# A change to a kernel

A Trainium2 kernel in raw Bass. Each change is traced through the code before it is run; then its result is given, and at the end why.

## The inputs

From the reference program:

~~~python
D_MODEL = 1024
BATCH = 1
SEQ = 512
DEPTH = 2
N_GROUPS = 4
GROUP = D_MODEL // N_GROUPS
CHUNK = 64
HGRN_HEADS = 4
GLA_HEADS = 4
GLA_KEY = GROUP // (2 * GLA_HEADS)
GLA_GATE_RANK = 16
GLA_GATE_NORM = 16.0
RWKV_HEADS = 4
RWKV_HEAD = GROUP // RWKV_HEADS
RWKV_DECAY_RANK = 64
RWKV_A_RANK = 64
RWKV_V_RANK = 32
RWKV_GATE_RANK = 160
RWKV_LNX_EPS = 64e-5
RET_HEADS = 4
RET_KEY = GROUP // RET_HEADS
ROPE_BASE = 10000.0
HGRN_COLS = (GROUP, GROUP, GROUP, GROUP)
GLA_COLS = (GLA_HEADS * GLA_KEY, GLA_HEADS * GLA_KEY, GROUP, GLA_GATE_RANK, GROUP)
RWKV_COLS = (GROUP, GROUP, GROUP, RWKV_DECAY_RANK, RWKV_A_RANK, RWKV_GATE_RANK)
RET_COLS = (GROUP, GROUP, GROUP, GROUP)
MIXER_COLS = (sum(HGRN_COLS), sum(GLA_COLS), sum(RWKV_COLS), sum(RET_COLS))
IN_COLS = sum(MIXER_COLS)
FFN_DENSE = 2816
N_EXPERTS = 8
TOP_K = 2
FFN_EXPERT = 1408
N_DENSE = (DEPTH + 1) // 2
N_MOE = DEPTH // 2
DN_ALPHA = (2.0 * DEPTH) ** 0.25
DN_BETA = (8.0 * DEPTH) ** -0.25
DEPTH_2 = 1
def setup_inputs(seed=0):
    out = dict(first_inputs(seed))
    for name, value in second_inputs(seed + 1).items():
        if name != "x":
            out[name + "_2"] = value
    return out
def setup_inputs(seed=0):
    import zlib
    import numpy as np
    out = dict(_drawn_inputs(seed))
    spreads = {}
    factors = {'hgrn_lb_logits': 2.89,
     'hgrn_norm_g': 21.505,
     'gla_gate_b': 3.937,
     'gla_norm_g': 18.705,
     'rwkv_w2': 3.565,
     'rwkv_a0': 3.14,
     'rwkv_k_k': 8.0,
     'rwkv_k_a': 5.276,
     'rwkv_r_k': 4.347,
     'rwkv_lnx_g': 28.781,
     'rwkv_lnx_b': 8.0,
     'rwkv_v0': 61.192,
     'conv_b_2': 2.984,
     'b_rg_2': 40.306,
     'b_ig_2': 22.272,
     'sinks_2': 4.179,
     'ffn2_post_g_2': 3.734,
     'rwkv_v1': 8.0,
     'rwkv_v2': 8.0}
    for name, (base, spread) in spreads.items():
        noise = np.random.default_rng([zlib.crc32(name.encode()), seed]).standard_normal(out[name].shape)
        drawn = base * np.exp(spread * noise) if base else spread * noise
        out[name] = jnp.asarray(drawn.astype(out[name].dtype))
    for name, factor in factors.items():
        out[name] = (out[name] * factor).astype(out[name].dtype)
    return out
~~~

## The kernel

This version passes the check below. Parts that the changes do not touch are left out, as marked.

~~~python
import numpy as np
import concourse.bass as bass
from concourse import mybir
F32 = mybir.dt.float32
I32 = mybir.dt.int32
U32 = mybir.dt.uint32
ACT = mybir.ActivationFunctionType
ALU = mybir.AluOpType
AX = mybir.AxisListType
P = 128
SEQ = 512
D = 1024
TT = SEQ // P
DT = D // P
HALF = 512
GROUP = 256
NHEAD = 4
HD = 64
# ... lines 19 to 21 left out
N_EXPERTS = 8
ALPHA = 4.0 ** 0.25
LN_EPS = 1e-5
# ... lines 25 to 32 left out
IN_PIECES = [[(1808, 256)], [(2064, 256)], [(2320, 256)], [(2576, 256)], [(2832, 32), (1536, 96)],
             [(0, 256)], [(256, 256)], [(1024, 256)], [(2864, 256)], [(3120, 256)],
             [(512, 512, 0)], [(512, 512, 4)], [(1280, 256, 0), (1552, 256, 0)], [(1280, 256, 4), (1552, 256, 4)], [(3376, 512, 0)], [(3376, 512, 4)]]
IN_UNITS = [two_tiles(RR), two_tiles(RK), two_tiles(RV), two_tiles(RWA), [("F", LOW, 0, 128)],
            two_tiles(HQ), two_tiles(HF), two_tiles(GQ), two_tiles(RQ), two_tiles(RKK)] + [[(kind, 512 * i, 0, 512)] for i in range(3) for kind in "AB"]
PW = 256
k_tiles = lambda piece: (piece[0][2], DT // 2) if len(piece[0]) > 2 else (0, DT)
PRAW, PSPL = 2, 3
NFT = 19
L2X, L2G, L2Q, L2K = 0, 4, 8, 12
# ... lines 43 to 49 stand in the diff
TOKW = 1536
PAR = {}
for _name, _n in (("lb0", 2), ("lb1", 2), ("gate_b", 1), ("mu", 9), ("w0", 2), ("a0", 2), ("k_k", 2), ("k_a", 2), ("r_k", 2), ("v0", 2)):
    PAR[_name] = (sum(n for _, n in PAR.values()), _n)
# ... lines 54 to 56 left out
LASTING = ("moe_", "ffn_gate_up_loaded", "w_piece_loaded")
ROT0 = 20480
SCR = 38912
FT0 = 23040
TOK0 = FT0 + NFT * SEQ
HT0 = TOK0 + TT * TOKW
ARENA = 44672
WSP0 = 2 * DT * SEQ
assert TOK0 + TT * TOKW == SCR and WSP0 + PSPL * 2 * DT * PW <= FT0 - D and HT0 + PRAW * DT * PW <= ARENA
FRING = 3
XR0 = 0
HID0 = XR0 + 2 * DT * SEQ
GRAW0 = HID0 + 2 * FU * SEQ
GSPL0 = GRAW0 + FRING * 2 * D
# ... lines 71 to 87 left out
SVN = NBLK * N_EXPERTS + 8
IOTA0 = SVW0 + TT * SVN
NBI0 = IOTA0 + CAP
SLOT_TMP = NBI0 + 8
DRING = 6
DLEAD = 4
# ... lines 94 to 99 stand in the diff
    CF[_name] = (sum(n for _, n in CF.values()), _n)
NCF = sum(n for _, n in CF.values())
LVT = 0
DIAG = LEVELS
# ... lines 104 to 121 left out
    def up(self, n=1, times=1):
        self.sent += n * times
        return self.sem, n
    def at(self, n):
        return self.sem, self.base + n
# ... lines 127 to 133 left out
    def link(self, ins):
        self(ins)
        self.wait()
# ... lines 137 to 139 left out
        self.dve = Steps(k.nc.vector, k.sig("dve_steps"))
        self.act = Steps(k.nc.scalar, k.sig("act_steps"))
    def sig(self, name):
        return self.k.sig(f"{self.name}_{name}")
class Early:
    def __init__(self, k, load, loaded, n, raw, split):
        self.k, self.nc, self.load, self.loaded, self.n, self.raw, self.split = k, k.nc, load, loaded, n, raw, split
    def sp_load(self):
        self.load(self.nc.sync)
    def act_round(self):
# ... lines 150 to 157 stand in the diff
        self.O, self.SQ, self.gate, self.out, self.eps, self.gain, self.add, self.center = O, SQ, gate, out, eps, gain, add, center
        SM, N = self.k.SM, TT * NHEAD
        self.mean, self.var = SM[:, small:small + N], SM[:, small + N:small + 2 * N]
        flat = lambda x: x.rearrange("p t n -> p (t n)").rearrange("p (n e) -> p n e", e=HD)
        self.o3, self.sq3 = flat(O), flat(SQ)
        self.squared, self.var_ready, self.root_ready = (self.sig(n) for n in ("outputs_squared", "head_variance_ready", "head_root_ready"))
        if center:
            self.centred = self.sig("outputs_centred")
    def per_head(self, x):
        return x.unsqueeze(2).broadcast_to([P, TT * NHEAD, HD])
    def dve_centre(self):
# ... lines 169 to 172 left out
        nc.vector.tensor_tensor(self.o3, self.o3, self.per_head(self.mean), ALU.subtract).then_inc(*self.centred.up())
    def act_square(self):
        nc = self.nc
        if self.center:
            nc.scalar.wait_ge(*self.centred.at(1))
# ... lines 178 to 180 left out
    def dve_variance(self):
# ... lines 182 to 184 left out
        nc.vector.tensor_scalar(self.var, self.var, 1.0 / HD, self.eps, ALU.mult, ALU.add).then_inc(*self.var_ready.up())
    def act_root(self):
        self.nc.scalar.wait_ge(*self.var_ready.at(1))
        self.nc.scalar.activation(self.var, self.var, ACT.Sqrt).then_inc(*self.root_ready.up())
    def dve_scale(self):
        nc, s = self.nc, self.dve
        nc.vector.wait_ge(*self.root_ready.at(1))
# ... lines 192 to 204 left out
        self.W, self.N = self.T * SEQ, self.hpt * HD
        self.V, self.DEC, self.VD = V, DEC, VD
        self.KT = KT.rearrange("p (c n) -> p c n", c=TT - 1)
        self.S = k.area(G_S, 2048)
        self.Z = [k.area(o, GROUP) for o in Z]
        self.turned, self.kt_ready, self.out_mm, self.o_ready, self.z_mm, self.z_ready, self.gate_ready = (self.sig(n) for n in (
            "keys_and_diagonal_products", "keys_and_diagonal_ready", "output_products", "outputs_ready", "state_products", "state_ready", "output_gate_ready"))
# ... lines 212 to 214 left out
        nc, PS = self.nc, self.k.PS
# ... lines 216 to 219 left out
                mm = nc.tensor.transpose(PS[:, o:o + P], self.K[:, j * SEQ + c * P:j * SEQ + (c + 1) * P], self.k.cf("ident"))
# ... lines 221 to 240 left out
        nc, PS, N = self.nc, self.k.PS, self.N
# ... lines 242 to 276 left out
class Decay(Linear):
    def decay(self, l, q, key, D, op, before, Q, prod):
        k = self.k
        self.l, self.q, self.K, self.D, self.op, self.before = l, q, key, D, op, before
# ... lines 281 to 284 left out
        self.cleared, self.prod_ready, self.tree, self.qk, self.mms, self.taken, self.corners, self.vd_ready, self.q_ready, self.f_ready, self.d_ready = (
            self.sig(n) for n in ("scores_cleared", "bare_products_ready", "block_decays_ready", "decayed_qk_ready", "score_products", "scores_taken",
                                  "corners_taken", "diagonal_values_ready", "queries_ready", "forget_ready", "decays_ready"))
# ... lines 288 to 292 left out
    def at(self, l):
        return G_PS + (l % 2) * 1024
# ... lines 295 to 339 left out
        nc, PS, h = self.nc, self.k.PS, 1 << l
# ... lines 341 to 360 left out
        block = self.D[l].rearrange("p (m u) -> p m u", u=2)
# ... lines 362 to 380 left out
    def act_take(self, l):
# ... lines 382 to 385 left out
        S = self.S.rearrange("p (n i) -> p n i", i=P)
        src = self.k.PS[:, self.at(l):self.at(l) + 1024].rearrange("p (n b s) -> p n b s", n=16, s=h)
        for b in range(64 // h):
            rows = slice(2 * b * h, (2 * b + 1) * h)
# ... lines 390 to 398 left out
        nc, PS = self.nc, self.k.PS
# ... lines 400 to 411 left out
class Hgrn(Decay):
    def __init__(self, k, l, before):
# ... lines 414 to 417 left out
        at = [G_D + 1024 - (2048 >> i) for i in range(1, LEVELS)]
        D = [f] + [k.area(at[i], 512 >> i) for i in range(LEVELS - 1)] + [dec]
# ... lines 420 to 464 left out
class Gla(Decay):
    def __init__(self, k, l, before):
        super().__init__(k, "gla")
        at = [G_D + 1024 - (1024 >> i) for i in range(LEVELS + 1)]
        D = [k.area(at[i], 512 >> i) for i in range(LEVELS + 1)]
# ... lines 470 to 475 left out
        self.loaded, self.gate_mm, self.biased, self.softplus, self.gate_open = (self.sig(n) for n in (
            "w2_loaded", "gate_product", "gate_biased", "softplus_done", "gate_open"))
    def sp_load(self):
        self.nc.sync.dma_start(self.w2, self.k.ap["gla_gate_w2"][self.l]).then_inc(*self.loaded.up(16))
# ... lines 480 to 494 left out
        s.link(nc.scalar.activation(self.g, self.g, ACT.Exp, scale=-1.0))
# ... lines 496 to 526 left out
        self.loaded, self.swapped, self.cosines, self.rotated, self.mms, self.kd_ready, self.s_ready = (self.sig(n) for n in (
            "tables_loaded", "rotary_swapped", "cosine_parts_ready", "rotary_ready", "score_products", "decayed_keys_ready", "scores_ready"))
# ... lines 529 to 531 left out
    def sp_load(self):
        sp, k = self.nc.sync, self.k
        sp.dma_start(self.sn, k.rotary[0]).then_inc(*self.loaded.up(16))
        sp.dma_start(self.cs, k.rotary[1]).then_inc(*self.loaded.up(16))
        sp.dma_start(self.tab, k.ap["ret_c"]).then_inc(*self.loaded.up(16))
# ... lines 537 to 614 left out
    def bank(self, b, n=HALF):
        return self.k.PS[:, R_PS + b * HALF:R_PS + b * HALF + n]
# ... lines 617 to 624 left out
        if (eng is nc.scalar or eng is nc.vector) and p in (4, 5) or eng is nc.tensor and p == 6:
# ... lines 626 to 673 left out
    def sp_load(self):
        sp, ap, l, n = self.nc.sync, self.k.ap, self.l, self.loaded
        sp.dma_start(self.w2a2[0:64, :], ap["rwkv_w2"][l]).then_inc(*n.up(16))
        sp.dma_start(self.w2a2[64:128, :], ap["rwkv_a2"][l]).then_inc(*n.up(16))
        if l > 0:
            sp.dma_start(self.v1, ap["rwkv_v1"][l - 1].rearrange("(a p) n -> p a n", p=P)).then_inc(*n.up(16))
            sp.dma_start(self.v2, ap["rwkv_v2"][l - 1]).then_inc(*n.up(16))
# ... lines 681 to 756 left out
                mm = nc.tensor.transpose(self.bank(2 + j)[:, c * P:(c + 1) * P], heads, self.k.cf("ident"))
# ... lines 758 to 838 left out
        self.PT, self.Y = self.r, self.v.rearrange("p (t n) -> p t n", n=GROUP)
# ... lines 840 to 854 left out
    def bank(self, b, n=HALF):
        return self.k.PS[:, R_PS + b * HALF:R_PS + b * HALF + n]
# ... lines 857 to 863 left out
        sp, ap, l, n = self.nc.sync, self.k.ap, self.l, self.g2_loaded
# ... lines 865 to 877 left out
        a, b, _, _ = self.pairs[i]
# ... lines 879 to 890 left out
        _, _, out, m = self.pairs[i]
# ... lines 892 to 903 left out
                mm = nc.tensor.transpose(self.k.PS[:, o:o + P], self.turns[i][:, j * SEQ + c * P:j * SEQ + (c + 1) * P], self.k.cf("ident"))
# ... lines 905 to 941 left out
                mm = nc.tensor.transpose(self.bank(h)[:, c * P:(c + 1) * P], self.U[:, h, c, :], self.k.cf("ident"))
# ... lines 943 to 981 left out
        nc, PS = self.nc, self.k.PS
# ... lines 983 to 990 left out
        nc, PS = self.nc, self.k.PS
# ... lines 992 to 1007 left out
        nc, PS = self.nc, self.k.PS
# ... lines 1009 to 1027 left out
        _, BT, KT, VT = self.tokens
# ... lines 1029 to 1075 left out
        nc, PS = self.nc, self.k.PS
# ... lines 1077 to 1095 left out
class Lru(Part):
# ... lines 1097 to 1114 left out
    def sp_load(self):
        sp = self.nc.sync
        sp.wait_ge(*self.zeroed.at(2))
        for w, name in ((self.Wr, "w_rg_2"), (self.Wi, "w_ig_2")):
            src = self.k.ap[name][0].rearrange("(j b) i o -> b i j o", b=2)
            for b in range(2):
                a = slice(b * HD, (b + 1) * HD)
                sp.dma_start(w[a, :, a], src[b]).then_inc(*self.loaded.up(16))
# ... lines 1123 to 1158 left out
        s.link(nc.scalar.activation(self.ls, self.ls, ACT.Exp, scale=-1.0))
# ... lines 1160 to 1248 left out
class Attention(Part):
# ... lines 1250 to 1255 left out
        self.S = [k.area(14336 + 1024 * i, HG, 256) for i in range(2)]
# ... lines 1257 to 1260 left out
        (self.loaded, self.mms, self.p_in, self.p_out, self.turned, self.pt_ready, self.o_mm, self.o_ready, self.sq, self.var_ready, self.root, self.y_mm, self.hi, self.lo) = (
            self.sig(n) for n in (
                "tables_loaded", "score_products", "softmax_ready", "softmax_exped", "probabilities_turned", "probabilities_ready", "output_products", "outputs_ready",
                "squares_summed", "variance_ready", "root_ready", "outputs_turned", "outputs_hi_ready", "outputs_lo_ready"))
# ... lines 1265 to 1272 left out
    def sp_load(self):
        sp, ap = self.nc.sync, self.k.ap
        sp.dma_start(self.MA, ap["window"]).then_inc(*self.loaded.up(16))
        sp.dma_start(self.snk, ap["rows"][13, 0:QH].partition_broadcast(P)).then_inc(*self.loaded.up(16))
# ... lines 1277 to 1293 left out
                mm = nc.tensor.transpose(self.k.PS[:, o:o + P], self.S[u % 2][:, self.slot(h), b * P:(b + 1) * P], self.k.cf("ident"))
# ... lines 1295 to 1367 left out
                mm = nc.tensor.transpose(self.k.bank(4 + j)[:, t * P:(t + 1) * P], self.O[:, t, j * P:(j + 1) * P], self.k.cf("ident"))
            mm.then_inc(*self.y_mm.up())
    def act_hi(self):
        nc = self.nc
        for j in range(4):
            nc.scalar.wait_ge(*self.y_mm.at(j + 1))
            nc.scalar.activation(self.k.XR[:, 0, 4 + j, :], self.k.bank(4 + j), ACT.Copy, scale=self.k.PAR[:, G_OUT + 4 + j:G_OUT + 5 + j]).then_inc(*self.hi.up())
    def dve_lo(self):
        nc = self.nc
        for j in range(4):
            nc.vector.wait_ge(*self.hi.at(j + 1))
            nc.vector.scalar_tensor_tensor(self.k.XR[:, 1, 4 + j, :], self.k.bank(4 + j), self.k.PAR[:, G_OUT + 4 + j:G_OUT + 5 + j],
                                           self.k.XR[:, 0, 4 + j, :].bitcast(F32), ALU.mult, ALU.subtract).then_inc(*self.lo.up())
    def dve_variance(self):
        nc = self.nc
        nc.vector.wait_ge(*self.sq.at(TT))
        nc.vector.tensor_scalar(self.ra, self.ra, 1.0 / 512, RMS_EPS, ALU.mult, ALU.add).then_inc(*self.var_ready.up())
    def act_root(self):
        self.nc.scalar.wait_ge(*self.var_ready.at(1))
        self.nc.scalar.activation(self.ra, self.ra, ACT.Sqrt).then_inc(*self.root.up())
# ... lines 1388 to 1390 left out
class Kernel:
    def __init__(self, nc, ap):
# ... lines 1393 to 1398 left out
        def place(name, n, at=None, dt=F32):
            off = self.placed if at is None else at + self.arena_at
            if at is None:
                self.placed += (n + 7) // 8 * 8
            return nc.alloc_sbuf_tensor_at(name, [P, n], dt, offset=base + 4 * off)[:, :]
        self.H = place("h_tok", TT * D).rearrange("p (t d) -> p t d", d=D)
        self.B = place("keep", 4096)
        self.CF = place("const_sb", NCF)
        self.PAR = place("par_sb", 2 * NPAR + 12)
        self.SM = place("small", P)
        self.arena_at = self.placed
        self.A = place("arena", ARENA)
        self.HT = self.A[:, HT0:HT0 + DT * SEQ].rearrange("p (k t) -> p k t", t=SEQ)
        self.XR = place("x_split", 2 * DT * SEQ, XR0, F32R).rearrange("p (s k t) -> p s k t", s=2, t=SEQ)
        self.HID = place("hidden_split", 2 * FU * SEQ, HID0, F32R).rearrange("p (s f t) -> p s f t", s=2, t=SEQ)
# ... lines 1414 to 1419 stand in the diff
        self.RANKS = self.area(ROW_TMP + 2 * TT + 384, TT, 8)
        self.SVW = self.A[:, SVW0:IOTA0].rearrange("p (t n) -> p t n", n=SVN)
        self.IOTA = self.A[:, IOTA0:NBI0]
        self.NBI = self.A[:, NBI0:NBI0 + 1].bitcast(I32)
        self.GRAW = self.A[:, GRAW0:GSPL0].rearrange("p (r n) -> p r n", r=FRING)
        self.DRAW = self.A[:, DRAW0:DSPL0].rearrange("p (r n) -> p r n", r=FRING)
        self.TMP = self.A[:, TMP0:TMP0 + 2 * SEQ].rearrange("p (r t) -> p r t", t=SEQ)
        self.PS = nc.alloc_psum_tensor("psum", [P, 8 * HALF], F32)
# ... lines 1428 to 1432 left out
    def sig(self, name):
        if name not in self.counts:
            if name not in self.spare and (self.made < MOST_SIGNALS or name.startswith(LASTING)):
                self.spare[name], self.made = Signal(self.nc, f"{name}_{self.made}"), self.made + 1
            self.counts[name] = self.spare.pop(name if name in self.spare else next(iter(self.spare)))
        return self.counts[name]
    def close(self):
        for name, s in list(self.counts.items()):
            s.base, s.sent = s.base + s.sent, 0
            if not name.startswith(LASTING):
                self.spare[name] = self.counts.pop(name)
# ... lines 1444 to 1446 left out
    def cf(self, name):
        a, n = CF[name]
        return self.CF[:, a:a + n]
# ... lines 1450 to 1452 left out
    def bank(self, b, n=HALF):
        return self.PS[:, b * HALF:b * HALF + n]
    def first_units(self, gate, up, kind="ffn", n=2):
        def ahead(sp):
            for r in range(n):
                for u, w in enumerate((gate, up)):
                    sp.dma_start(self.GRAW[:, r, u * D:(u + 1) * D].rearrange("p (k f) -> p k f", k=DT),
                                 w[:, r * P:(r + 1) * P].rearrange("(k p) f -> p k f", p=P)).then_inc(*self.sig(f"{kind}_gate_up_loaded{r}").up(16))
        return ahead
# ... lines 1462 to 1471 left out
    def stage_ffn(self, passes, gate_w, up_w, down_w, factor):
        nc, H, XR, HID, TMP = self.nc, self.H, self.XR, self.HID, self.TMP
# ... lines 1474 to 1479 left out
        G, N = passes * FU, passes * 2 * FU
# ... lines 1481 to 1630 left out
    def area(self, off, *dims):
        n = int(np.prod(dims))
        a = self.A[:, off:off + n]
        if len(dims) == 2:
            a = a.rearrange("p (a b) -> p a b", b=dims[1])
        elif len(dims) == 3:
            a = a.rearrange("p (a b c) -> p a b c", b=dims[1], c=dims[2])
        return a
# ... lines 1639 to 1644 left out
        loaded = self.sig("inputs_loaded")
        with nc.Block() as block:
            @block.sync
            def _(sp):
                sp.dma_start(self.H, ap["x"][0].rearrange("(t p) d -> p t d", p=P)).then_inc(*loaded.up(16))
                sp.dma_start(self.CF[:, :], ap["const_f"]).then_inc(*loaded.up(16))
                sp.dma_start(self.PAR[:, 0:2 * NPAR], ap["par"]).then_inc(*loaded.up(16))
                sp.dma_start(self.MASK, ap["const_i"]).then_inc(*loaded.up(16))
                sp.dma_start(self.B[:, NCI * P + 1024:NCI * P + 1536], ap["const_g"]).then_inc(*loaded.up(16))
                ahead(sp)
                sp.wait_ge(*loaded.at(80))
            @block.vector
            def _(dve):
                dve.wait_ge(*loaded.at(80))
                for l in range(2):
                    a = PAR["mu"][0] + l * NPAR
                    nc.vector.tensor_scalar(self.SM[:, OWN_MU + 9 * l:OWN_MU + 9 * l + 9], self.PAR[:, a:a + 9], -1.0, 1.0, ALU.mult, ALU.add).then_inc(*self.sig("dve_steps").up())
        self.close()
    def stage_to_feature(self, src, dst, scale=None, split=None, ahead=None, early=None):
        nc, PS = self.nc, self.PS
        turned, moved, parts = self.sig("turned_to_feature"), self.sig("feature_tile_copied"), self.sig("feature_tile_split")
        ident = self.cf("ident")
        with nc.Block() as block:
            @block.sync
            def _(sp):
                if ahead is not None:
                    ahead(sp)
            @block.tensor
            def _(pe):
                for k in range(DT):
                    for t in range(TT):
                        mm = nc.tensor.transpose(PS[:, k * HALF + t * P:k * HALF + (t + 1) * P], src[:, t, k * P:(k + 1) * P], ident)
                    mm.then_inc(*turned.up())
            @block.scalar
            def _(act):
                for k in range(DT):
                    act.wait_ge(*turned.at(k + 1))
                    if split is not None:
                        nc.scalar.activation(split[:, 0, k, :], self.bank(k), ACT.Copy, scale=1.0 if scale is None else scale(k)).then_inc(*parts.up())
                    elif k % 2 == 0:
                        nc.scalar.activation(dst[:, k, :], self.bank(k), ACT.Copy, scale=1.0 if scale is None else scale(k)).then_inc(*moved.up())
# ... lines 1686 to 1701 left out
    def load_piece(self, sp, w, pieces, raw_at, p):
        (k0, nk), width, at = k_tiles(pieces[p]), sum(x[1] for x in pieces[p]), 0
        raw = self.area(raw_at, PRAW, DT * PW)[:, p % PRAW, 0:nk * width].rearrange("p (k c) -> p k c", k=nk)
        for c, n, *_ in pieces[p]:
            sp.dma_start(raw[:, :, at:at + n], w[k0 * P:(k0 + nk) * P, c:c + n].rearrange("(k p) c -> p k c", p=P)).then_inc(*self.sig(f"w_piece_loaded{p % PRAW}").up(16))
            at += n
    def first_pieces(self, w, pieces, raw_at):
        return lambda sp: [self.load_piece(sp, w, pieces, raw_at, p) for p in range(PRAW)]
    def stage_stream(self, w, pieces, units, raw_at, copy_out, engines=2, row=None, shift=None, beside=None, ring=PSPL, banks=8, early=0):
        nc, XR, WSPL = self.nc, self.XR, self.WSPL
        loaded = [self.sig(f"w_piece_loaded{r}") for r in range(PRAW)]
        hi, lo, used, done, row_loaded = (self.sig(n) for n in ("w_piece_hi_ready", "w_piece_lo_ready", "w_piece_used", "projection_products", "gain_rows_loaded"))
        copied = [self.sig("projection_copied_act"), self.sig("projection_copied_dve")]
        raw = self.area(raw_at, PRAW, DT * PW)
# ... lines 1716 to 1720 left out
        for j, (_, u, t) in enumerate(flat):
# ... lines 1722 to 1725 left out
        turn = lambda j: turns[j]
# ... lines 1727 to 1823 left out
            def _(pool):
                if beside is not None:
                    beside(pool, None)
# ... lines 1827 to 1830 left out
        def copy_out(engine, u, t, j):
            kind, where, _, n = u
            b = j % banks
            out, src = (ft(where)[0:n, :], self.bank(b)[0:n, :]) if kind == "F" else (tok(where, n)[:, t, :], self.bank(b, n))
            return nc.vector.tensor_copy(out, src) if engine else nc.scalar.activation(out, src, ACT.Copy)
# ... lines 1836 to 1840 left out
        self.stage_stream(w, pieces, units, HT0, copy_out, row=row, shift=shift, beside=beside, ring=PSPL if l is None else IN_RING, banks=banks, early=0 if l == 0 else 1)
    def rotary_beside(self):
# ... lines 1843 to 1845 left out
        loaded, step, angles, trig, stored = (self.sig(n) for n in ("positions_loaded", "dve_steps", "angles_ready", "sines_ready", "rotary_stored"))
# ... lines 1847 to 1850 left out
        def turn(dve, turn):
# ... lines 1852 to 1888 left out
    def stage_mixers(self, l):
        nc = self.nc
        E = Retention(self)
        H = Hgrn(self, l, E)
# ... lines 1893 to 1895 left out
        with nc.Block() as block:
            @block.sync
            def _(sp):
                E.sp_load()
                L.sp_load()
                R.sp_gate_weights()
                sp.wait_ge(*R.g2_loaded.at(32))
                sp.wait_ge(*E.loaded.at(48))
# ... lines 1904 to 2062 left out
            def _(dve):
# ... lines 2064 to 2142 left out
                R.dve_extra()
                L.dve_out(3)
                R.dve_gate()
                L.dve_variance()
# ... lines 2147 to 2157 stand in the diff
        st, mv, rs = self.area(2 * D, TT, 12), self.area(2 * D + 48, TT, 2), self.area(2 * D + 64, TT)
        loaded, var_ready, root_ready, step, normed = (self.sig(n) for n in ("gain_rows_loaded", "variance_ready", "root_ready", "dve_steps", "rows_normed"))
        with nc.Block() as block:
            @block.sync
            def _(sp):
                sp.dma_start(G, row_g.partition_broadcast(P)).then_inc(*loaded.up(16))
                sp.dma_start(Bb, row_b.partition_broadcast(P)).then_inc(*loaded.up(16))
# ... lines 2165 to 2171 left out
            def _(dve):
# ... lines 2173 to 2180 left out
                nc.vector.tensor_scalar(rs, mv[:, :, 1:2].rearrange("p t n -> p (t n)"), LN_EPS, None, ALU.add).then_inc(*var_ready.up())
# ... lines 2182 to 2184 left out
                dve.wait_ge(*root_ready.at(1))
                s.link(nc.vector.reciprocal(rs, rs))
                for t in range(TT):
                    s(nc.vector.scalar_tensor_tensor(H[:, t, :], H[:, t, :], rs[:, t:t + 1], Bb, ALU.mult, ALU.add))
            @block.scalar
            def _(act):
                act.wait_ge(*var_ready.at(1))
                nc.scalar.activation(rs, rs, ACT.Sqrt).then_inc(*root_ready.up())
# ... lines 2193 to 2232 stand in the diff
                s.link(nc.vector.tensor_reduce(sm, pr, AX.X, ALU.add))
                s.link(nc.vector.reciprocal(sm, sm))
                s.link(nc.vector.tensor_tensor(pr, pr, bc(sm), ALU.mult))
# ... lines 2236 to 2251 left out
            def _(act):
                for r in range(FRING):
                    act.wait_ge(*units[r].at(0))
                    nc.scalar.activation(GSPL[:, r, 0, :], GRAW[:, r, :], ACT.Copy).then_inc(*rounded.up())
                act.wait_ge(*centred.at(1))
                nc.scalar.activation(pr, lg, ACT.Exp).then_inc(*exped.up())
        self.close()
    def block_one(self):
        ap = self.ap
        Y = self.HT.rearrange("p k t -> p (k t)").rearrange("p (t d) -> p t d", d=D)
        self.stage_load(self.first_pieces(ap["w_in"][0], IN_PIECES, HT0))
        self.stage_to_feature(self.H, None, split=self.XR)
        for l in range(2):
            rows = ap["rows"]
            front, rotary = RwkvFront(self, l), self.rotary_beside() if l == 0 else None
            def beside(eng, p):
                front.beside(eng, p)
                if rotary is not None:
# ... lines 2270 to 2289 stand in the diff
            early = self.early_piece(ap["w_in"][1], IN_PIECES) if l == 0 else self.swiglu_unit(ap["ffn1_w_gu_2"][0])
            self.stage_layer_norm(rows[l * 5 + 2], rows[l * 5 + 3], early=early)
            if l == 0:
                self.stage_to_feature(self.H, None, split=self.XR, early=early)
        self.first_of_two = early
    def stage_slots(self):
        nc, H, SM = self.nc, self.H, self.SM
# ... lines 2297 to 2300 left out
        step, ready, mms, iota_in, cleared = (self.sig(n) for n in ("dve_steps", "slot_inputs_ready", "slot_products", "slot_iota_loaded", "token_rows_cleared"))
        stored, ranks = [self.sig(f"moe_expert_rows_stored{i}") for i in range(2)], self.RANKS
        FAR = -4096.0
        with nc.Block() as block:
            @block.sync
            def _(sp):
                sp.dma_start(self.IOTA, self.ap["slot_iota"].partition_broadcast(P)).then_inc(*iota_in.up(16))
                sp.wait_ge(*cleared.at(2))
                for i, x in enumerate(self.expert_rows):
                    sp.dma_start(x.rearrange("(e s) d -> e s d", s=ROWS_EACH)[:, ZERO_ROW, :], self.area(YMAIN0, 2, HALF)[0:N_EXPERTS, i, :]).then_inc(*stored[i].up(16))
                sp.wait_ge(*iota_in.at(16))
            @block.gpsimd
            def _(pool):
                pool.memset(self.area(YMAIN0, 2, HALF)[0:N_EXPERTS], 0.0).then_inc(*cleared.up())
                pool.memset(self.area(XR0 + D, D), 0.0).then_inc(*cleared.up())
            @block.scalar
            def _(act):
                for n in ("gate_up_hi_ready", "down_hi_ready", "silu_done", "hidden_hi_ready", "tokens_hi_ready", "main_rows_out", "tail_rests_moved"):
                    act.sem_inc(*self.sig("moe_" + n).up(8))
# ... lines 2320 to 2353 left out
    def stage_moe(self, gate_w, up_w, down_w):
        nc, H, HID, TMP, XE, PSEL = self.nc, self.H, self.HIDS, self.TMP, self.XE, self.PSEL
        GSPL, DSPL, GRAW, DRAW, SM = self.GSPL, self.DSPL, self.GRAW, self.DRAW, self.SM
        N, E, DU = CAP, N_EXPERTS, 2 * FU
# ... lines 2358 to 2360 left out
        rows, more = self.area(XR0, D), self.area(XR0 + D, D)
# ... lines 2362 to 2382 left out
        def before(f, L, ring=FRING):
# ... lines 2384 to 2395 left out
        with nc.Block() as block:
# ... lines 2397 to 2430 left out
            def _(pe):
                def gather():
                    ident = self.cf("ident")
# ... lines 2434 to 2443 left out
                def gate_up(w, f, k=0):
# ... lines 2445 to 2451 left out
                    for u in range(2):
                        out = self.bank(2 * (f % 2) + u, 2 * N)
                        for k8 in range(DT):
                            wt = [GSPL[:, r, s, (u * DT + k8) * P:(u * DT + k8 + 1) * P] for s in range(2)]
                            hi = lambda start, stop: nc.tensor.matmul(out, wt[0], XE[:, k8, :, :].rearrange("p s n -> p (s n)"), start=start, stop=stop)
                            lo = lambda: nc.tensor.matmul(out[:, N:2 * N], wt[1], XE[:, k8, 0, :], start=False, stop=False)
# ... lines 2458 to 2501 left out
                    nc.tensor.matmul(self.bank(7, P), self.cf("ident"), self.cf("ident"), start=True, stop=True)
# ... lines 2503 to 2507 left out
            def _(pool):
# ... lines 2509 to 2512 left out
                def find_places():
# ... lines 2514 to 2516 left out
                    split = lambda x: x.rearrange("p (i t) e -> p i t e", i=2)
# ... lines 2518 to 2737 left out
        loaded, copied = self.sig("inputs_loaded"), self.sig("residual_added")
        with nc.Block() as block:
            @block.sync
            def _(sp):
                sp.dma_start(self.PAR[:, 0:64], ap["par2"]).then_inc(*loaded.up(16))
                sp.wait_ge(*loaded.at(16))
            @block.vector
            def _(dve):
                nc.vector.tensor_copy(self.X2, self.H).then_inc(*copied.up())
        self.close()
    def root_mean_square(self, dve, s, x, junk, ss, n, eps, var_ready, root_ready, factor=1.0):
# ... lines 2749 to 2783 left out
            def _(dve):
                s = Steps(dve, step)
                self.norm_factor(dve, s, ss, sums, var_ready, root_ready, 1)
                dve.sem_inc(*factor_ready.up())
                for t in (0, 2):
                    s(nc.vector.tensor_scalar(H[:, t, :], X2[:, t, :], ss[:, t:t + 1], None, ALU.mult))
# ... lines 2790 to 2843 left out
    def stage_two_mixers(self, w, rl, ra):
        nc = self.nc
        R, A = Lru(self, rl), Attention(self, ra)
        with nc.Block() as block:
            @block.sync
            def _(sp):
                A.sp_load()
                R.sp_load()
                sp.wait_ge(*R.conv.at(3))
                sp.wait_ge(*R.pool_conv.at(1))
                self.load_piece(sp, w, OUT_PIECES, FT0, 0)
                sp.wait_ge(*R.gated.at(1))
                self.load_piece(sp, w, OUT_PIECES, FT0, 1)
            @block.gpsimd
            def _(pool):
                R.pool_zero()
                R.pool_convolve(3)
                R.pool_inputs()
                R.pool_decay_squares()
# ... lines 2863 to 2935 left out
        def copy_out(engine, u, t, j):
            y, b = self.H[:, t, u[1]:u[1] + u[3]], self.bank(j % 8, u[3])
            if u[4] == 0:
                return nc.vector.tensor_scalar(y, b, rl[:, t:t + 1], None, ALU.mult)
            nc.vector.wait_ge(*self.sig("projection_copied_dve").at(j + 1 - TT))
            return nc.vector.scalar_tensor_tensor(y, b, ra[:, t:t + 1], y, ALU.mult, ALU.add)
# ... lines 2942 to 3050 left out
~~~

## The check

Each version is built for the chip and then run in the instruction-level simulator with its race detector on. The run must end, and the outputs must be finite and agree with the reference within bounds. A version can fail by a data race, a semaphore race, a deadlock, NaN or inf, wrong values, a read of memory that it has not written, or a refusal by the build. The simulator fills memory that was never written with NaN and refuses most reads of bytes that still belong to an earlier tile. The race detector takes semaphore waits and drains, with what follows from them, as order. Queue order serves between TensorE's matmuls and transposes, except in the row-tile case below; on another engine it does not order a compute instruction's write after an earlier compute instruction's read, whatever the distance. It also counts as data races, when nothing orders them, two engines on one PSUM bank and 32-partition quadrant, reads included; two matmuls from different row tiles of one tiling mode into one bank and quadrant; and two Pool instructions in which different Q7 cores both read or both write the same 16 partitions, the cores being counted from each operand's start partition. A wait on an engine's compute instruction covers its earlier compute instructions. Most reads of SBUF or PSUM bytes last written under another tensor's name are refused, padding included.

## Change 1, to the kernel above

~~~diff
--- before.py
+++ after.py
@@ -43,7 +43,6 @@
 IN2_PIECES = [[(256 * i, 256)] for i in range(6)] + [[(1536, 64), (1536, 64), (1600, 64), (1600, 64)], [(1664, 128)]]
 IN2_UNITS = [two_tiles(2 * i) for i in range(7)] + [[("T", 0, 0, 128)]]
 OUT_PIECES = [[(512 * i, 512, k)] for i in range(2) for k in (0, 4)]
-OUT_UNITS = [[(kind, 512 * i, 0, 512)] for i in range(2) for kind in "AB"]
 PART_UNITS = [[("T", 512 * i, 0, 512, part)] for i in range(2) for part in range(2)]
 QH = 8
 PRE1, PRE_MIX, PRE2, G_OUT, CONV_W, CONV_B, B_RG, B_IG, LAM = 0, 8, 16, 24, 32, 48, 52, 56, 60
@@ -94,6 +93,11 @@
 YTAIL0 = SLOT_TMP + (DRING - FRING) * HALF
 YMAIN0 = XR0 + 2 * D + 16
 YHIGH0 = YMAIN0 + 2 * HALF
+OUT_RAW = GSPL0 + 8 * D
+OUT_SPLIT = GSPL0 + 4 * D
+OUT_ROWS = GRAW0 - 2 * D
+OUT_TMP = HT0 + DT * SEQ
+assert OUT_RAW + PRAW * DT * PW <= HT0 and WSP0 + 4 * DT * PW <= OUT_ROWS and OUT_TMP + 256 <= ARENA
 assert SLOT_TMP + 336 <= GRAW0 and YTAIL0 + 2 * HALF <= GRAW0 and YHIGH0 + 2 * TT * HALF <= HID0
 CF = {}
 for _name, _n in (("ident", 128), ("headcol", 8), ("invf", 1), ("iota8", 8), ("token", TT)):
@@ -150,8 +154,10 @@
         nc = self.nc
         nc.scalar.wait_ge(*self.loaded.at(self.n))
         nc.scalar.activation(self.split[:, 0], self.raw, ACT.Copy).then_inc(*self.k.sig("early_rounded_part").up())
-    def dve_rest(self):
-        nc = self.nc
+    def dve_rest(self, here=False):
+        nc = self.nc
+        if here:
+            nc.vector.wait_ge(*self.k.sig("early_rounded_part").at(1))
         nc.vector.tensor_tensor(self.split[:, 1], self.raw, self.split[:, 0].bitcast(F32), ALU.subtract).then_inc(*self.k.sig("early_rest").up())
 class HeadNorm(Part):
     def norm(self, O, SQ, gate, out, eps, small, center=False, gain=None, add=None):
@@ -1414,6 +1420,7 @@
         self.GSPL = place("gate_up_split", FRING * 4 * D, GSPL0, F32R).rearrange("p (r s u k f) -> p r s (u k f)", r=FRING, s=2, u=2, f=P)
         self.DSPL = place("down_split", FRING * 2 * HALF, DSPL0, F32R).rearrange("p (r s n) -> p r s n", r=FRING, s=2)
         self.WSPL = [place(f"w_split{r}", 2 * DT * PW, WSP0 + r * 2 * DT * PW, F32R).rearrange("p (s n) -> p s n", s=2) for r in range(PSPL)]
+        self.WOUT = [self.WSPL[0], self.WSPL[1], place("w_split_out", 2 * DT * PW, OUT_SPLIT, F32R).rearrange("p (s n) -> p s n", s=2)]
         self.HIDS = place("hidden_slots_split", 2 * FU * CAP, HIDS0, F32R).rearrange("p (f n) -> p f n", f=FU)
         self.XE = place("x_slots_split", 2 * DT * CAP, XE0, F32R).rearrange("p (k s t) -> p k s t", s=2, t=CAP)
         self.PSEL = place("pick", TT * CAP, PSEL0, F32R).rearrange("p (t n) -> p t n", n=CAP)
@@ -2147,11 +2154,143 @@
                 L.dve_scale()
                 L.dve_gate()
         self.close()
-    def out_project(self, w):
-        def copy_out(engine, u, t, j):
-            y = self.H[:, t, u[1]:u[1] + u[3]]
-            return self.nc.vector.scalar_tensor_tensor(y, y, ALPHA, self.bank(j % 8, u[3]), ALU.mult, ALU.add)
-        self.stage_stream(w, OUT_PIECES, OUT_UNITS, FT0, copy_out, engines=1)
+    def stage_out(self, w, row_g, row_b, early=None, ahead=None, router=None):
+        nc, H, XR, W, ident = self.nc, self.H, self.XR, self.WOUT, self.cf("ident")
+        raw = self.area(OUT_RAW, PRAW, DT * PW)
+        G, Bb = self.area(OUT_ROWS, D), self.area(OUT_ROWS + D, D)
+        rw, st, mv, rs = self.area(OUT_TMP, DT, N_EXPERTS), self.area(OUT_TMP + 64, TT, 12), self.area(OUT_TMP + 112, TT, 2), self.area(OUT_TMP + 120, TT)
+        loaded = [self.sig(f"w_piece_loaded{r}") for r in range(PRAW)]
+        hi, lo, used, first_done, done, first_added, added, rows_in, step, var_ready, root_ready, normed, turned, parts, moved = (self.sig(n) for n in (
+            "w_piece_hi_ready", "w_piece_lo_ready", "w_piece_used", "first_half_products", "projection_products", "first_half_added", "second_half_added",
+            "gain_rows_loaded", "dve_steps", "variance_ready", "root_ready", "rows_normed", "turned_to_feature", "feature_tile_split", "feature_tile_copied"))
+        routed, router_in = self.sig("router_products"), self.sig("moe_router_loaded")
+        KH = DT // 2
+        last = TT - 1
+        with nc.Block() as block:
+            @block.sync
+            def _(sp):
+                for r in (row_g, row_b):
+                    sp.dma_start(G if r is row_g else Bb, r.partition_broadcast(P)).then_inc(*rows_in.up(16))
+                for p in range(PRAW, 4):
+                    sp.wait_ge(*hi.at(p - PRAW + 1))
+                    sp.wait_ge(*lo.at(p - PRAW + 1))
+                    self.load_piece(sp, w, OUT_PIECES, OUT_RAW, p)
+                if router is not None:
+                    sp.dma_start(rw, router.rearrange("(k p) e -> p k e", p=P)).then_inc(*router_in.up(16))
+                if early is not None:
+                    early.sp_load()
+                if ahead is not None:
+                    ahead(sp)
+            @block.tensor
+            def _(pe):
+                def products(p, t, out, opens, closes):
+                    ws = [W[p % 3][:, s, :].rearrange("p (k c) -> p k c", k=KH) for s in range(2)]
+                    for k in range(KH):
+                        xs = [XR[:, s, (p % 2) * KH + k, t * P:(t + 1) * P] for s in range(2)]
+                        for q, (a, b) in enumerate(((xs[0], ws[0]), (xs[0], ws[1]), (xs[1], ws[0]))):
+                            mm = nc.tensor.matmul(out, a, b[:, k, :], start=opens and k == 0 and q == 0, stop=closes and k == KH - 1 and q == 2)
+                    return mm
+                def turn(t):
+                    if t == 0:
+                        pe.wait_ge(*first_added.at(TT))
+                    elif t >= 2:
+                        pe.wait_ge(*moved.at(2 * (t - 1)))
+                    for b in range(2):
+                        pe.wait_ge(*normed.at(t + 1 + (b if t == last else 0)))
+                        for k in range(KH):
+                            mm = nc.tensor.transpose(self.bank(2 * (t % 2) + b)[:, k * P:(k + 1) * P], H[:, t, (b * KH + k) * P:(b * KH + k + 1) * P], ident)
+                        mm.then_inc(*turned.up())
+                def route(t):
+                    if t == 0:
+                        pe.wait_ge(*router_in.at(16))
+                    pe.wait_ge(*moved.at(2 * t + 2))
+                    for k in range(DT):
+                        mm = nc.tensor.matmul(self.bank(4)[:, t * 8:(t + 1) * 8], self.HT[:, k, t * P:(t + 1) * P], rw[:, k, :], start=k == 0, stop=k == DT - 1)
+                    mm.then_inc(*routed.up())
+                for p in range(2):
+                    pe.wait_ge(*hi.at(p + 1))
+                    pe.wait_ge(*lo.at(p + 1))
+                    for t in range(TT):
+                        mm = products(p, t, self.bank(t), p == 0, p == 1)
+                        if p == 1:
+                            mm.then_inc(*first_done.up())
+                    if p == 0:
+                        mm.then_inc(*used.up())
+                for t in range(TT):
+                    for p in range(2, 4):
+                        if t == 0:
+                            pe.wait_ge(*hi.at(p + 1))
+                            pe.wait_ge(*lo.at(p + 1))
+                        mm = products(p, t, self.bank(4 + t), p == 2, p == 3)
+                        if p == 2 and t > 1 and router is not None:
+                            route(t - 2)
+                    mm.then_inc(*done.up())
+                    if t > 0:
+                        turn(t - 1)
+                if router is not None:
+                    route(last - 1)
+                turn(last)
+                if router is not None:
+                    route(last)
+            @block.scalar
+            def _(act):
+                for p in range(4):
+                    act.wait_ge(*loaded[p % PRAW].at(16 * (p // PRAW)))
+                    if p == 3:
+                        act.wait_ge(*used.at(1))
+                    nc.scalar.activation(W[p % 3][:, 0, :], raw[:, p % PRAW, :], ACT.Copy).then_inc(*hi.up())
+                if early is not None:
+                    early.act_round()
+                for t in range(TT):
+                    act.wait_ge(*var_ready.at(t + 1))
+                    nc.scalar.activation(rs[:, t:t + 1], rs[:, t:t + 1], ACT.Sqrt).then_inc(*root_ready.up())
+                    for b in range(2):
+                        bank = self.bank(2 * (t % 2) + b).rearrange("p (k n) -> p k n", n=P)
+                        act.wait_ge(*turned.at(2 * t + b + 1))
+                        if router is None:
+                            nc.scalar.activation(XR[:, 0, b * KH:(b + 1) * KH, t * P:(t + 1) * P], bank, ACT.Copy).then_inc(*parts.up())
+                        else:
+                            nc.scalar.activation(self.HT[:, b * KH:(b + 1) * KH, t * P:(t + 1) * P], bank, ACT.Copy).then_inc(*moved.up())
+            @block.vector
+            def _(dve):
+                s = Steps(dve, step)
+                def rests(t):
+                    for b in range(2):
+                        dve.wait_ge(*parts.at(2 * t + b + 1))
+                        x = [XR[:, i, b * KH:(b + 1) * KH, t * P:(t + 1) * P] for i in range(2)]
+                        nc.vector.tensor_tensor(x[1], self.bank(2 * (t % 2) + b).rearrange("p (k n) -> p k n", n=P), x[0].bitcast(F32), ALU.subtract).then_inc(*moved.up())
+                for p in range(4):
+                    dve.wait_ge(*hi.at(p + 1))
+                    nc.vector.tensor_tensor(W[p % 3][:, 1, :], raw[:, p % PRAW, :], W[p % 3][:, 0, :].bitcast(F32), ALU.subtract).then_inc(*lo.up())
+                for t in range(TT):
+                    y = H[:, t, 0:HALF]
+                    dve.wait_ge(*first_done.at(t + 1))
+                    nc.vector.scalar_tensor_tensor(y, y, ALPHA, self.bank(t), ALU.mult, ALU.add).then_inc(*first_added.up())
+                for t in range(TT):
+                    dve.wait_ge(*first_added.at(t + 1))
+                    s(nc.vector.bn_stats(st[:, t, 0:6], H[:, t, 0:HALF]))
+                if early is not None:
+                    early.dve_rest(here=True)
+                dve.wait_ge(*rows_in.at(32))
+                for t in range(TT):
+                    y = H[:, t, HALF:D]
+                    dve.wait_ge(*done.at(t + 1))
+                    nc.vector.scalar_tensor_tensor(y, y, ALPHA, self.bank(4 + t), ALU.mult, ALU.add).then_inc(*added.up())
+                    dve.wait_ge(*added.at(t + 1))
+                    s.link(nc.vector.bn_stats(st[:, t, 6:12], y))
+                    s.link(nc.vector.bn_aggr(mv[:, t, :], st[:, t, :]))
+                    nc.vector.tensor_scalar(rs[:, t:t + 1], mv[:, t, 1:2], LN_EPS, None, ALU.add).then_inc(*var_ready.up())
+                    s(nc.vector.scalar_tensor_tensor(H[:, t, :], H[:, t, :], mv[:, t, 0:1], G, ALU.subtract, ALU.mult))
+                    dve.wait_ge(*root_ready.at(t + 1))
+                    s.link(nc.vector.reciprocal(rs[:, t:t + 1], rs[:, t:t + 1]))
+                    for a in ((0, D),) if t < last else ((0, HALF), (HALF, D)):
+                        y = H[:, t, a[0]:a[1]]
+                        nc.vector.scalar_tensor_tensor(y, y, rs[:, t:t + 1], Bb[:, a[0]:a[1]], ALU.mult, ALU.add).then_inc(*normed.up())
+                    if t > 0 and router is None:
+                        rests(t - 1)
+                if router is None:
+                    rests(last)
+        self.close()
     def stage_layer_norm(self, row_g, row_b, early=None, ahead=None):
         nc, H = self.nc, self.H
         G, Bb = self.area(0, D), self.area(D, D)
@@ -2193,40 +2332,27 @@
                 if early is not None:
                     early.act_round()
         self.close()
-    def router_rows(self, router):
-        def ahead(sp):
-            sp.dma_start(self.area(0, DT, N_EXPERTS), router.rearrange("(k p) e -> p k e", p=P)).then_inc(*self.sig("moe_router_loaded").up(16))
-        return ahead
     def stage_router(self):
         nc, SM, GSPL, GRAW = self.nc, self.SM, self.GSPL, self.GRAW
-        rw = self.area(0, DT, N_EXPERTS)
         units = [self.sig(f"moe_gate_up_loaded{r}") for r in range(FRING)]
         rounded, rests = self.sig("first_gate_up_rounded"), self.sig("first_gate_up_rests")
         lg, pr, top, idx, idf = self.area(64, TT, 8), self.area(96, TT, 8), self.area(128, TT, 8), self.area(160, TT, 8), self.area(192, TT, 8)
         hot, hot2, mx, sm = self.area(224, TT, 8), self.area(256, TT, 8), self.area(288, TT, 1), self.area(292, TT, 1)
         gates = SM[:, 0:32].rearrange("p (t e) -> p t e", e=8)
-        loaded, mms, centred, exped, step, rows = (self.sig(n) for n in ("moe_router_loaded", "router_products", "router_centred", "router_exped", "dve_steps", "token_rows_stored"))
+        centred, exped, step, rows = (self.sig(n) for n in ("router_centred", "router_exped", "dve_steps", "token_rows_stored"))
         bc = lambda x: x.broadcast_to([P, TT, 8])
         with nc.Block() as block:
             @block.sync
             def _(sp):
                 sp.dma_start(self.tokens.rearrange("(t p) d -> p t d", p=P), self.H).then_inc(*rows.up(16))
                 sp.wait_ge(*rows.at(16))
-            @block.tensor
-            def _(pe):
-                pe.wait_ge(*loaded.at(0))
-                for t in range(TT):
-                    for k in range(DT):
-                        mm = nc.tensor.matmul(self.PS[:, t * 8:(t + 1) * 8], self.HT[:, k, t * P:(t + 1) * P], rw[:, k, :], start=k == 0, stop=k == DT - 1)
-                mm.then_inc(*mms.up())
             @block.vector
             def _(dve):
                 s = Steps(dve, step)
                 for r in range(FRING):
                     dve.wait_ge(*rounded.at(r + 1))
                     nc.vector.tensor_tensor(GSPL[:, r, 1, :], GRAW[:, r, :], GSPL[:, r, 0, :].bitcast(F32), ALU.subtract).then_inc(*rests.up())
-                dve.wait_ge(*mms.at(1))
-                s.link(nc.vector.tensor_copy(lg, self.PS[:, 0:32].rearrange("p (t e) -> p t e", e=8)))
+                s.link(nc.vector.tensor_copy(lg, self.bank(4, 32).rearrange("p (t e) -> p t e", e=8)))
                 s.link(nc.vector.tensor_reduce(mx, lg, AX.X, ALU.max))
                 nc.vector.tensor_tensor(lg, lg, bc(mx), ALU.subtract).then_inc(*centred.up())
                 dve.wait_ge(*exped.at(1))
@@ -2270,20 +2396,17 @@
                     rotary(eng, p)
             self.project(ap["w_in"][l], IN_PIECES, IN_UNITS, rows[l * 5 + 4], self.ft, self.tok, l=l, beside=beside)
             self.stage_mixers(l)
-            self.stage_to_feature(Y, None, split=self.XR, ahead=self.first_pieces(ap["w_out"][l], OUT_PIECES, FT0))
-            self.out_project(ap["w_out"][l])
+            self.stage_to_feature(Y, None, split=self.XR, ahead=self.first_pieces(ap["w_out"][l], OUT_PIECES, OUT_RAW))
             if l == 0:
                 split = lambda w: w.rearrange("d (e f) -> e d f", f=FPASS)
                 gw, uw = split(ap["ffn_w_gate"][0]), split(ap["ffn_w_up"][0])
                 dw = ap["ffn_w_down"][0].rearrange("(e f) d -> e f d", f=FPASS)
                 early = self.early_unit(gw[0], uw[0])
-                self.stage_layer_norm(rows[0], rows[1], early=early)
-                self.stage_to_feature(self.H, None, split=self.XR, early=early)
+                self.stage_out(ap["w_out"][l], rows[0], rows[1], early=early)
                 self.stage_ffn(2, lambda i: gw[i], lambda i: uw[i], lambda i: dw[i], ALPHA)
             else:
                 gwm, uwm, dwm = ap["moe_w_gate"][0], ap["moe_w_up"][0], ap["moe_w_down"][0]
-                self.stage_layer_norm(rows[5], rows[6], ahead=self.first_units(gwm[0], uwm[0], "moe", FRING))
-                self.stage_to_feature(self.H, self.HT, ahead=self.router_rows(ap["moe_router"][0]))
+                self.stage_out(ap["w_out"][l], rows[5], rows[6], ahead=self.first_units(gwm[0], uwm[0], "moe", FRING), router=ap["moe_router"][0])
                 self.stage_router()
                 self.stage_slots()
                 self.stage_moe(lambda i, ahead=0: gwm[ahead:][i], lambda i, ahead=0: uwm[ahead:][i], lambda i: dwm[i])
~~~

### Trace

1. The diff in order.
- OUT_UNITS goes.
- Offsets OUT_RAW, OUT_SPLIT, OUT_ROWS, OUT_TMP arrive with an assert.
- `dve_rest(here)` can wait on `early_rounded_part`.
- WOUT adds tensor `w_split_out`.
- `out_project` becomes `stage_out`: weight split, products in banks 0-7, layer norm per token tile, transposes into banks 0-3, router products in bank 4.
- `router_rows` and the PE block of `stage_router` go; the logits come from bank 4.
- `block_one` calls `stage_out` instead of three stages.

2. Addresses, in floats. With FFN_DENSE 2816 in two passes of 128-row units, FU is 11. HID0 = 8192, GRAW0 = 8192+11264 = 19456, GSPL0 = 25600, HT0 = 38912.
- W0 is 8192..12288 and W1 12288..16384; OUT_ROWS is 17408..19456; GRAW is 19456..25600.
- GSPL slot 0 is 25600..29696, w_split_out 29696..33792, OUT_RAW 33792..37888.
- HT is 38912..43008. In OUT_TMP rw is 43008..43072, st to 43120, mv to 43128, rs to 43132.
- The asserts read 37888 <= 38912, 16384 <= 17408 and 43264 <= 44672. Nothing live overlaps; XR is 0..8192.

3. Names. Raw pieces, gain rows, rw, st, mv, rs and HT are all slices of the arena, written and read there. W halves are written by ACT and DVE under the `w_split` names that PE reads. XR stays `x_split`. The body of `early_unit` is left out; GRAW and slot 0 of GSPL are what the offsets leave free.

4. Weight ring. W[p % 3] gives W0, W1, W2, W0. Could p=3 overwrite W0 under PE? ACT does `act.wait_ge(*used.at(1))`, incremented by the last p=0 matmul; DVE's low half follows `hi.at(4)`. DVE's p=0 read of W0's high half is covered too, since PE waited for lo 1 first. Raw slot 0 is reloaded after hi 1 and lo 1, slot 1 after hi 2 and lo 2. `loaded[p % PRAW].at(16 * (p // PRAW))` gives 0, 0, 16, 16: pieces 0 and 1 come from the preceding stage, and each piece is one DMA. Layout: width 512, four k tiles, 2048 floats, matching `(k c)` with KH=4.

5. Accumulation. p=0 opens bank t for t=0..3 and p=1 closes it; one group per bank. p=2 and p=3 do the same in bank 4+t, with rows (p%2)*4+k of XR. Piece order (0,k0), (0,k4), (512,k0), (512,k4) agrees. By the Trainium skill's PSUM page `first_mm` clears bits for its whole bank on the quadrants it writes, so interleaved groups that each use a start on the same quadrants would need different banks. The open sum is untouched.

6. Does route(0) reach bank 4 before DVE's read of it? It waits moved 2; ACT's copy follows turned, turn(0) follows normed 1, and normed 1 follows DVE's add from bank 4. Later routes open columns 8..31 with their own starts; cleared bits leave the finished columns' data in place.

7. Transposes into banks 0-3. turn(0) waits `first_added.at(TT)`, so DVE has read all four. turn(2) reuses banks 0,1 after moved 2; turn(3) reuses 2,3 after moved 4. Without the router, moved comes from DVE, which waited for parts from ACT, so both readers are covered. ACT and DVE never share a bank at once: DVE reads bank b only after ACT's parts for it, while ACT goes to the other bank. The skill counts read against read as a collision, and this order removes it.

8. XR overwritten while PE still multiplies? turn(t) comes after products(t), and ACT writes only columns t*128..t*128+127 after turned. At t=0 the columns are 0..127 while products(2) reads 256..383. Disjoint. DVE's rest write follows parts.

9. DVE hazards. The Trainium skill warns that the DRAIN does not make a same-engine read-after-write safe, so each link matters.
- First half: `first_added.at(t + 1)` precedes bn_stats.
- Second half: `added.at(t + 1)`, then a linked bn_stats and a linked bn_aggr. The first bn_stats carries a step, so the link covers it before H is rewritten.
- `(H - mean) * G` carries a step; the linked reciprocal covers it before the last multiply-add.
- rs[t] goes DVE, ACT via var_ready, back via root_ready.
The body of Steps is left out; the removed-from-path layer norm used the same sequence of calls.

10. normed counts. t=0,1,2 give 1,2,3; t=3 gives 4 and 5. turn(3) waits 4 for b=0 and 5 for b=1; turn(2) waits 3 for both halves. These fit.

11. Cycle test, no router. DVE at t=1 waits root_ready 2; ACT reaches it after turned 2; turn(0) follows products(1) and needs normed 1. rests(0) needs parts 2, then moved 2. At t=3, root_ready 4 needs turned 6, from turn(2), which needs normed 3 and moved 2, both earlier. turn(3) needs moved 4 from rests(1), done during t=2. With router: route(0) needs moved 2, route(1) at t=3 needs moved 4 from turn(1), then turn(2), route(2) with moved 6, turn(3), route(3) with moved 8. Each is met by earlier work. No cycle.

12. Early unit. SP loads it after the four pieces, ACT rounds it before its token loop, and DVE waits `early_rounded_part` at 1 before the rest. The same stage owns the counter, so the base is right. The other layer norm keeps `dve_rest()` in a separate stage.

13. Router hand-over. The removed waits were `mms` and `loaded.at(0)`. The load wait is now `router_in.at(16)` within the stage, a lasting signal whose base is 0 at first use. Nothing waits on `routed`; is the bank 4 read ordered? It sits behind the end of a Block. `stage_to_feature`'s last HT copies were read in the next Block with no semaphore between, and the printed rules count drains, so the Block end must order finished engine work. No printed line of the intervening code writes bank 4. GRAW prefetches are still waited for by `units[r].at(0)`.

14. Operands. Each DVE instruction has at most one PSUM input; bn_stats spans 512; router products remain float32 on both sides. MOST_SIGNALS is left out; the stage wants about twenty signals, well below the mixers' use.

15. Forecast: no fault is found. The riskiest access is route(0)'s write into bank 4 after DVE's read, closed by `pe.wait_ge(*moved.at(2 * t + 2))` through turned and normed. Residual risk lies in left-out lines.

Verdict before the run: it passes the check (chance of passing: 86 in 100).

### Result

The version passed the check.

## Why change 1 passed

A near version failed with a data race:

~~~text
RaceCondition: Single-core race (core 0)
READ(arena_54) without proper synchronization with prior op WRITE(arena_54) that updates ffn_gate_up_loaded0_111 to 16, but this READ only waited on ffn_gate_up_loaded0_111 >= 0. The prior op is SDMA packets on HWDGE queue of SP (qSPDynamicHW) engines 0,1,2,3,4,5,6,7,8,9,10,11,12,13,14,15 (#42 on engine 0).
Prior Instruction I-3073 :  SP DMACopy out=[dt.float32@arena_54_set+19456:[[44672, 128], [128, 8], [1, 128]]] in=[dt.float32@in_ffn_w_gate_set:[[2816, 128], [360448, 8], [1, 128]]] queue=qSPDynamicHW mode=Copy oob_is_err=True cce_op=AluOpType.bypass single_packet=False ant_dge_precooked=True  update:S[ffn_gate_up_loaded0_111]+=16
[cut]
~~~

From that version to this one:

~~~diff
--- before.py
+++ after.py
@@ -155,6 +155,8 @@
         nc.scalar.wait_ge(*self.loaded.at(self.n))
         nc.scalar.activation(self.split[:, 0], self.raw, ACT.Copy).then_inc(*self.k.sig("early_rounded_part").up())
-    def dve_rest(self):
-        nc = self.nc
+    def dve_rest(self, here=False):
+        nc = self.nc
+        if here:
+            nc.vector.wait_ge(*self.k.sig("early_rounded_part").at(1))
         nc.vector.tensor_tensor(self.split[:, 1], self.raw, self.split[:, 0].bitcast(F32), ALU.subtract).then_inc(*self.k.sig("early_rest").up())
 class HeadNorm(Part):
@@ -2269,5 +2271,5 @@
                     s(nc.vector.bn_stats(st[:, t, 0:6], H[:, t, 0:HALF]))
                 if early is not None:
-                    early.dve_rest()
+                    early.dve_rest(here=True)
                 dve.wait_ge(*rows_in.at(32))
                 for t in range(TT):
~~~

The place where the near version breaks is DVE's read of `self.raw` in `early.dve_rest`. In `stage_out`, `early.sp_load()` issues the DMA into that buffer, and ACT and DVE read it, all inside one Block. Only ACT waits for the load directly, in `nc.scalar.wait_ge(*self.loaded.at(self.n))`. The line that keeps DVE right is `nc.vector.wait_ge(*self.k.sig("early_rounded_part").at(1))`, run because of `here=True`. ACT increments that semaphore only after its load wait, so DVE is ordered after the DMA, and after ACT's write of `self.split[:, 0]`.

The near version called `early.dve_rest()` without this wait. Its message names DMA I-3073 writing `arena_54_set+19456`, which is GRAW0, with `ffn_gate_up_loaded0_111`, and a READ that "only waited on ffn_gate_up_loaded0_111 >= 0". The reading instruction is cut off, but is likely DVE's subtract, since the differing lines only add its wait.

The deciding rule comes from the check: semaphore waits, with what follows from them, give order. The DMA skill page agrees that only the full increment shows that all data landed, so the missing wait would also be a hazard on a chip (not run). In `stage_layer_norm` followed by `stage_to_feature`, `early` was handed to two stages, with a Block end between them.

The trace in hindsight. The forecast was right. Step 12 decided it: "DVE waits `early_rounded_part` at 1 before the rest". It did not spell out that ACT's own wait on the load carries the order through to DVE, and step 15 named a different access as riskiest.

GRAW0 = 19456 in step 2 agrees with the message's offset.

Steps 3, 9, 13 and 14 rested partly on left-out lines: the `early_unit` body, the Steps body, the code between the stages and MOST_SIGNALS. The pass settles these for the simulator, including the unsemaphored read of bank 4 after the Block end and the absence of a deadlock over `moved` and `normed`. It settles nothing about a chip.

To carry over. When a helper that was split across two Blocks is called inside one, check for every engine reading a DMA-loaded buffer which semaphore wait, direct or through another engine, replaces the order the Block end gave.
